# A change to a kernel

A Trainium2 kernel in Tile. Each change is traced through the code before it is run; then its result is given, and at the end why.

## The inputs

From the reference program:

~~~python
D_MODEL = 2048
BATCH = 1
SEQ = 1024
DEPTH = 1
GRID_W = 64
CTX_LEN = 256
N_MIXERS = 2
N_HEADS = 16
HEAD_DIM = D_MODEL // N_HEADS
NA_MAX_ROWS = 8
NA_COLS = 16
CONV_WIDTH = 3
N_EXPERTS = 16
EC_FACTOR = 2
D_FF_EXPERT = D_MODEL // 2
N_MOD = 6
RMS_EPS = 1e-6
NEG_INF = -1e30
N_CONV_LAYERS = (DEPTH + N_MIXERS - 1) // N_MIXERS
N_NA_LAYERS = DEPTH // N_MIXERS
kernel_name = "hybrid_shortconv_natten_ecmoe_dit"
_drawn_inputs = setup_inputs
def setup_inputs(seed: int = 0) -> dict:
    key = jax.random.key(seed)
    ks = jax.random.split(key, 20)
    D, F, E = D_MODEL, D_FF_EXPERT, N_EXPERTS
    nrm = jax.random.normal
    return {
        'x': nrm(ks[0], (BATCH, SEQ, D), jnp.float32),
        'c': nrm(ks[1], (BATCH, D), jnp.float32),
        'ctx': nrm(ks[2], (BATCH, CTX_LEN, D), jnp.float32),
        'c_ctx': nrm(ks[3], (D,), jnp.float32),
        'w_ada': nrm(ks[4], (DEPTH, D, N_MOD * D), jnp.float32) * (0.5 * D ** -0.5),
        'b_ada': nrm(ks[5], (DEPTH, N_MOD * D), jnp.float32) * 0.01,
        'norm_g': 1.0 + 0.02 * nrm(ks[6], (DEPTH, 2, D), jnp.float32),
        'conv_w_in': nrm(ks[7], (N_CONV_LAYERS, D, 3 * D), jnp.float32) * D ** -0.5,
        'conv_w': nrm(ks[8], (N_CONV_LAYERS, CONV_WIDTH, D), jnp.float32) * CONV_WIDTH ** -0.5,
        'conv_w_out': nrm(ks[9], (N_CONV_LAYERS, D, D), jnp.float32) * D ** -0.5,
        'attn_w_qkv': nrm(ks[10], (N_NA_LAYERS, D, 3 * D), jnp.float32) * D ** -0.5,
        'attn_w_out': nrm(ks[11], (N_NA_LAYERS, D, D), jnp.float32) * D ** -0.5,
        'attn_rpb': 0.1 * nrm(ks[12], (N_NA_LAYERS, N_HEADS, 2 * NA_MAX_ROWS - 1, 2 * NA_COLS - 1), jnp.float32),
        'w_router': nrm(ks[13], (DEPTH, D, E), jnp.float32) * D ** -0.5,
        'w1': nrm(ks[14], (DEPTH, E, D, F), jnp.float32) * D ** -0.5,
        'w3': nrm(ks[15], (DEPTH, E, D, F), jnp.float32) * D ** -0.5,
        'w2': nrm(ks[16], (DEPTH, E, F, D), jnp.float32) * F ** -0.5,
        'final_g': 1.0 + 0.02 * nrm(ks[17], (D,), jnp.float32),
    }
def setup_inputs(seed=0):
    import zlib
    import numpy as np
    out = dict(_drawn_inputs(seed))
    spreads = {}
    factors = {'b_ada': 3.645, 'norm_g': 3.933, 'final_g': 2.823}
    for name, (base, spread) in spreads.items():
        noise = np.random.default_rng([zlib.crc32(name.encode()), seed]).standard_normal(out[name].shape)
        drawn = base * np.exp(spread * noise) if base else spread * noise
        out[name] = __import__('jax').numpy.asarray(drawn.astype(out[name].dtype))
    for name, factor in factors.items():
        out[name] = (out[name] * factor).astype(out[name].dtype)
    return out
~~~

## The kernel

This version passes the check below. Parts that the changes do not touch are left out, as marked.

~~~python
from contextlib import ExitStack
import concourse.bass as bass
import concourse.tile as tile
from concourse import mybir
from concourse._compat import with_exitstack
F32 = mybir.dt.float32
F32R = mybir.dt.float32r
BF16 = mybir.dt.bfloat16
I32 = mybir.dt.int32
AF = mybir.ActivationFunctionType
OP = mybir.AluOpType
AX = mybir.AxisListType
P = 128
N = 1024
D = 2048
E = 16
F = 1024
CAP = 128
NC_ = N // P
KD = D // P
KF = F // P
EPS = 1e-6
NSLOT = 36
NPART = 10
def dram(t, offset, *dims):
    return bass.AP(tensor=t.tensor, offset=t.offset + offset, ap=[list(d) for d in dims])
@with_exitstack
def hybrid_layer(ctx: ExitStack, tc: tile.TileContext, x, c, w_ada, b_ada, norm_g, w_in, w_conv, w_out,
# ... lines 29 to 32 left out
    consts = ctx.enter_context(tc.tile_pool(name="consts", bufs=1))
    slots = ctx.enter_context(tc.tile_pool(name="slots", bufs=NSLOT))
    scratch = ctx.enter_context(tc.tile_pool(name="scratch", bufs=1, space=bass.MemoryType.DRAM))
    psum = ctx.enter_context(tc.tile_pool(name="psum", bufs=2, space=bass.MemoryType.PSUM))
    ctx.enter_context(tc.manual_schedule())
    def slot(dtype=F32, name="s"):
        return slots.tile([P, 1024], dtype, name=name, tag="s")
    def part(name):
        return slots.tile([P, 1024], F32R, name=name, tag="p", bufs=NPART)
    def acc_bank():
        return psum.tile([P, 512], F32, name="acc", tag="acc", bufs=6)
    def tr_bank():
        return psum.tile([P, 512], F32, name="tr", tag="tr", bufs=2)
    mm = nc.tensor.matmul
    def v3(t, b=128):
        return t.rearrange("p (a b) -> p a b", b=b)
    def split(raw, hi=None, lo=None):
        hi = part("hi") if hi is None else hi
        lo = part("lo") if lo is None else lo
        nc.scalar.copy(hi, raw)
        nc.vector.tensor_sub(lo, raw, hi.bitcast(F32))
        return hi, lo
    def rsqrt(y, v):
        nc.gpsimd.tensor_tensor(y, v, mhalf.to_broadcast([P, v.shape[1]]), op=OP.pow)
    ident = consts.tile([P, P], F32, name="ident")
    iot = consts.tile([P, P], F32, name="iot")
    nc.gpsimd.iota(iot, pattern=[[1, P]], base=0, channel_multiplier=-1, allow_small_or_imprecise_dtypes=True)
    nc.vector.tensor_scalar(ident, iot, 0.0, None, op0=OP.is_equal)
    before = consts.tile([P, P], BF16, name="before")
    nc.vector.tensor_scalar(before, iot, 0.0, None, op0=OP.is_gt)
    ones_b = consts.tile([P, P], BF16, name="ones_b")
    nc.vector.memset(ones_b, 1.0)
    ones = consts.tile([P, 1], F32, name="ones")
    nc.vector.memset(ones, 1.0)
    mhalf = consts.tile([P, 1], F32, name="mhalf")
    nc.vector.memset(mhalf, -0.5)
    slot_ids = iot
    nc.gpsimd.iota(slot_ids, pattern=[[1, P]], base=0, channel_multiplier=0, allow_small_or_imprecise_dtypes=True)
    work = ctx.enter_context(ExitStack())
    wp = work.enter_context(tc.tile_pool(name="work", bufs=2))
    rows = slot(name="rows")[:, :P]
    nc.scalar.dma_start(rows[0:16], dram(c, 0, [P, 16], [1, P]))
    nc.scalar.dma_start(rows[16:48], dram(norm_g, 0, [P, 32], [1, P]))
    nc.scalar.dma_start(rows[48:96], dram(w_conv, 0, [P, 48], [1, P]))
    nc.scalar.dma_start(rows[96:128], dram(b_ada, 0, [P, 32], [1, P]))
    wr = consts.tile([P, KD, E], F32, name="wr")
    nc.scalar.dma_start(wr, dram(w_router, 0, [E, P], [P * E, KD], [1, E]))
    ps = tr_bank()
    nc.tensor.transpose(ps[:, :P], rows, ident)
    cols = consts.tile([P, P], F32, name="cols")
    nc.vector.tensor_copy(cols, ps[:, :P])
    silu_c = consts.tile([P, KD], F32, name="silu_c")
    nc.scalar.activation(silu_c, cols[:, 0:16], AF.Silu)
    ng1, ng2 = cols[:, 16:32], cols[:, 32:48]
    ba1 = cols[:, 96:112]
    nc.vector.tensor_scalar(cols[:, 112:128], cols[:, 112:128], 1.0, None, op0=OP.add)
    ba2 = cols[:, 112:128]
    def wc(i, j):
        return cols[:, 48 + 16 * i + j:49 + 16 * i + j]
    rows2 = slot(name="rows2")[:16, :P]
    nc.scalar.dma_start(rows2, dram(final_g, 0, [P, 16], [1, P]))
    ps = tr_bank()
    nc.tensor.transpose(ps[:, :16], rows2, ident[:16, :16])
    fgc = consts.tile([P, KD], F32, name="fgc")
    nc.vector.tensor_copy(fgc, ps[:, :16])
    g2c = consts.tile([P, KD], F32, name="g2c")
    def spread(dst, col, b):
        ps = tr_bank()
        for i in range(4):
            nc.tensor.transpose(ps[:, i * P:(i + 1) * P], col[:, 4 * b + i:4 * b + i + 1].to_broadcast([P, P]), ident)
        nc.scalar.copy(dst, ps)
    G1 = consts.tile([P, KD], F32, name="G1")
    S1 = consts.tile([P, KD], F32, name="S1")
    G2 = consts.tile([P, KD], F32, name="G2")
    S2 = consts.tile([P, KD], F32, name="S2")
    ada1_acc, ada1_raw, ada1_n = {}, {}, [0]
    def load_ada1(upto):
        while ada1_n[0] < min(upto, 32):
            i = ada1_n[0]
            g, q = divmod(i, 4)
            ada1_raw[i] = []
            for m in range(2):
                t = slot(name="wa")
                nc.sync.dma_start(v3(t, 256), dram(w_ada, q * 4 * P * 6 * D + m * D + g * 256,
                                                   [6 * D, P], [P * 6 * D, 4], [1, 256]))
                ada1_raw[i].append(t)
            ada1_n[0] += 1
    def load_win(h):
        n, half = divmod(h, 2)
        j, part = divmod(n, 3)
        col = (2, 1, 0)[part] * D + j * P
        t = slot(name="wraw")
        nc.sync.dma_start(v3(t), dram(w_in, half * 8 * P * 3 * D + col, [3 * D, P], [P * 3 * D, 8], [1, P]))
        return t
    xcol = []
    for j in range(KD):
        t = slot(name="xcol")
        nc.sync.dma_start(v3(t), dram(x, j * P, [D, P], [P * D, NC_], [1, P]))
        xcol.append(t)
        if j % 2 and j < 12:
            load_ada1(j // 2 + 1)
    raws, whl = {}, {}
    hhi, hlo = [None] * KD, [None] * KD
    def win_split(h):
        whl[h] = split(raws.pop(h))
    def conv_in_mm(banks, h, k8, first, last):
        whi, wlo = whl[h]
        k = (h % 2) * 8 + k8
        ws, wl = whi[:, k8 * P:(k8 + 1) * P], wlo[:, k8 * P:(k8 + 1) * P]
        for i, (w, hh) in enumerate(((ws, hhi[k]), (ws, hlo[k]), (wl, hhi[k]))):
            for b in range(2):
                mm(banks[b], w, hh[:, b * 512:(b + 1) * 512], start=first and i == 0, stop=last and i == 2)
    banks = {}
    def conv_k(k):
        for n in range(3):
            conv_in_mm(banks[n], 2 * n + k // 8, k % 8, k == 0, k == KD - 1)
    def ada1_dve(i):
        g, q = divmod(i, 4)
        acc = ada1_acc[g]
        for kk in range(3 if q < 3 else 2):
            k = 4 * q + kk
            for m in range(2):
                w = v3(ada1_raw[i][m], 256)[:, kk]
                if k == 0:
                    nc.vector.tensor_scalar(acc[:, m], w, silu_c[:, k:k + 1], None, op0=OP.mult)
                else:
                    nc.vector.scalar_tensor_tensor(acc[:, m], w, silu_c[:, k:k + 1], acc[:, m],
                                                   op0=OP.mult, op1=OP.add)
    ada1_ps = {}
    def ada1_pe(i):
        g, q = divmod(i, 4)
        if q == 0:
            ada1_ps[g] = tr_bank()
        ps = ada1_ps[g]
        for kk in range(3 if q < 3 else 2, 4):
            k = 4 * q + kk
            for m in range(2):
                w = v3(ada1_raw[i][m], 256)[:, kk]
                for b in range(2):
                    mm(ps[:, 2 * m + b:2 * m + b + 1], w[:, b * P:(b + 1) * P], silu_c[:, k:k + 1],
                       start=q == 0 and m == 0 and b == 0, stop=False, skip_group_check=True)
    def hT(j):
        th = slot(name="hT")
        hi, lo = (part("hi"), part("lo")) if j < 2 else (slot(F32R, "hi"), slot(F32R, "lo"))
        nc.scalar.activation(hi, xT_t[j], AF.Identity, bias=S1[:, j:j + 1], scale=G1[:, j:j + 1])
        nc.scalar.activation(th, xT_t[j], AF.Identity, bias=S1[:, j:j + 1], scale=G1[:, j:j + 1])
        xT_t[j] = None
        hhi[j], hlo[j] = hi, lo
        return lambda: nc.vector.tensor_sub(lo, th, hi.bitcast(F32))
    ss = consts.tile([P, KD, NC_], F32, name="ss")
    xT_t = []
    def ada1_step(i):
        g, q = divmod(i, 4)
        if q == 0:
            ada1_acc[g] = wp.tile([P, 2, 256], F32, name="ada_acc")
        ada1_dve(i)
        ada1_pe(i)
        load_ada1(i + (7 if i < 12 else 4))
    def ada1_sum(g):
        acc, ps = ada1_acc.pop(g), ada1_ps[g]
        for m in range(2):
            for b in range(2):
                mm(ps[:, 2 * m + b:2 * m + b + 1], acc[:, m, b * P:(b + 1) * P], ones, start=False, stop=True,
                   skip_group_check=True)
    for j in range(KD):
        t = slot(name="xT")
        for b in range(2):
            ps = acc_bank()
            for i in range(4):
                nc.tensor.transpose(ps[:, i * P:(i + 1) * P], xcol[j][:, (4 * b + i) * P:(4 * b + i + 1) * P], ident)
            nc.scalar.copy(t[:, b * 512:(b + 1) * 512], ps)
        xT_t.append(t)
        sq = slot(name="sq")
        if j % 2:
            nc.scalar.activation(sq, xcol[j], AF.Square)
        else:
            nc.gpsimd.tensor_tensor(sq, xcol[j], xcol[j], op=OP.mult)
        nc.vector.tensor_reduce(ss[:, j], v3(sq), axis=AX.X, op=OP.add)
        xcol[j] = None
        if j % 2:
            ada1_step(j // 2)
            if j % 8 == 7:
                ada1_sum(j // 8)
    st = consts.tile([P, 3, NC_], F32, name="st")
    nc.vector.tensor_reduce(st[:, 0], ss.rearrange("p j c -> p c j"), axis=AX.X, op=OP.add)
    nc.vector.tensor_scalar(st[:, 1], st[:, 0], 1.0 / D, EPS, op0=OP.mult, op1=OP.add)
    rsqrt(st[:, 0], st[:, 1])
    rrow = slot(name="rrow")
    for b in range(2):
        ps = acc_bank()
        for i in range(4):
            nc.tensor.transpose(ps[:, i * P:(i + 1) * P],
                                st[:, 0, 4 * b + i:4 * b + i + 1].to_broadcast([P, P]), ident)
        nc.scalar.copy(rrow[:, b * 512:(b + 1) * 512], ps)
    for j in range(KD):
        if j < 2:
            nc.vector.tensor_mul(xT_t[j], xT_t[j], rrow)
        else:
            nc.gpsimd.tensor_tensor(xT_t[j], xT_t[j], rrow, op=OP.mult)
    banks = {n: [acc_bank(), acc_bank()] for n in range(3)}
    for n in range(3):
        raws[2 * n] = load_win(2 * n)
    lo_todo = []
    def ada1_finish(g):
        ps = ada1_ps.pop(g)
        d2 = slice(2 * g, 2 * g + 2)
        nc.vector.tensor_add(S1[:, d2], ps[:, 0:2], ba1[:, d2])
        nc.vector.tensor_add(G1[:, d2], ps[:, 2:4], ba2[:, d2])
        nc.vector.tensor_mul(G1[:, d2], G1[:, d2], ng1[:, d2])
        lo_todo.extend([hT(2 * g), hT(2 * g + 1)])
    ada1_finish(0)
    for n in range(3):
        win_split(2 * n)
    for g in range(2, 8):
        for q in range(4):
            ada1_step(4 * g + q)
            if q == 0:
                ada1_finish(g - 1)
            if q and lo_todo:
                lo_todo.pop(0)()
                if g == 2 and lo_todo and q > 1:
                    lo_todo.pop(0)()
            if q > 1:
                k = 2 * (g - 2) + q - 2
                conv_k(k)
                if k == 7:
                    for n in range(3):
                        whl.pop(2 * n)
                        raws[2 * n + 1] = load_win(2 * n + 1)
            if g == 6 and q == 0:
                for n in range(3):
                    win_split(2 * n + 1)
        ada1_sum(g)
    while lo_todo:
        lo_todo.pop(0)()
    ada1_finish(7)
    conv_k(12)
    conv_k(13)
    while lo_todo:
        lo_todo.pop(0)()
    for h in range(6, 9):
        raws[h] = load_win(h)
    for k in (14, 15):
        conv_k(k)
    mods = scratch.tile([1, D], F32, name="mods")
    ada_units = [(m, q) for m in (2, 3, 4, 5) for q in range(4)]
    ada_loads = [(u, kk) for u in range(len(ada_units)) for kk in range(8)]
    ada_raw, ada_acc = {}, {}
    def ada_load(i):
        if i >= len(ada_loads):
            return
        u, kk = ada_loads[i]
        m, q = ada_units[u]
        col = m * D + q * 512
        if kk == 0:
            a = wp.tile([P, 512], F32, name="ada_acc")
            nc.gpsimd.memset(a, 0.0)
            nc.gpsimd.dma_start(a[0:1], dram(b_ada, col, [512, 1], [1, 512]))
            ada_acc[u] = a
        t = slot(name="ada_raw").rearrange("p (a b) -> p a b", b=512)
        nc.sync.dma_start(t, dram(w_ada, kk * 2 * P * 6 * D + col, [6 * D, P], [P * 6 * D, 2], [1, 512]))
        ada_raw[i] = t
    def ada_use(i):
        if i < 0 or i >= len(ada_loads):
            return
        u, kk = ada_loads[i]
        m, q = ada_units[u]
        t, a = ada_raw.pop(i), ada_acc[u]
        for r in range(2):
            k = 2 * kk + r
            nc.vector.scalar_tensor_tensor(a, t[:, r], silu_c[:, k:k + 1], a, op0=OP.mult, op1=OP.add)
        if kk < 7:
            return
        ps = tr_bank()
        if m == 2:
            mm(ps[0:1], ones, a, start=True, stop=True)
            row = a[0:1]
            nc.scalar.copy(row, ps[0:1])
            nc.gpsimd.dma_start(mods[:, q * 512:(q + 1) * 512], row)
        else:
            for i in range(4):
                mm(ps[:, i:i + 1], a[:, i * P:(i + 1) * P], ones, start=True, stop=True)
            s = slice(4 * q, 4 * q + 4)
            if m in (3, 5):
                nc.vector.tensor_copy((S2 if m == 3 else g2c)[:, s], ps[:, :4])
            else:
                nc.vector.scalar_tensor_tensor(G2[:, s], ps[:, :4], 1.0, ng2[:, s], op0=OP.add, op1=OP.mult)
    zd = scratch.tile([KD, P, N], F32, name="zd")
    conv = {}
    def evac(n):
        j, part = divmod(n, 3)
        bk = banks.pop(n)
        if part == 0:
            u = slot(name="u")
            for b in range(2):
                nc.scalar.copy(u[:, b * 512:(b + 1) * 512], bk[b])
            conv[j] = u
        elif part == 1:
            u = conv[j]
            for b in range(2):
                s = slice(b * 512, (b + 1) * 512)
                nc.vector.tensor_mul(u[:, s], bk[b], u[:, s])
            t = slot(name="cv")
            nc.vector.tensor_scalar(t, u, wc(1, j), None, op0=OP.mult)
            nc.vector.scalar_tensor_tensor(t[:, 1:], u[:, :N - 1], wc(0, j), t[:, 1:], op0=OP.mult, op1=OP.add)
            nc.vector.scalar_tensor_tensor(t[:, :N - 1], u[:, 1:], wc(2, j), t[:, :N - 1], op0=OP.mult, op1=OP.add)
            conv[j] = t
        else:
            t = conv.pop(j)
            for b in range(2):
                s = slice(b * 512, (b + 1) * 512)
                nc.vector.tensor_mul(t[:, s], bk[b], t[:, s])
            nc.gpsimd.dma_start(zd[j], t)
    NH = 96
    LA = 4
    for n in range(3):
        whl.pop(2 * n + 1)
    for h in range(9, 6 + LA):
        raws[h] = load_win(h)
    for h in (6, 7):
        whl[h] = split(raws.pop(h), slot(F32R, "hi"), slot(F32R, "lo"))
    for n in range(3):
        evac(n)
    PARTS = ((0, 3), (3, 3), (6, 2))
    wo_seq = [(pt, q, kp) for pt in range(3) for q in range(4) for kp in range(8)]
    wraw, wo, zraw, zhl, xq_t = {}, {}, {}, {}, {}
    wo_n = [0, 0]
    def wo_load():
        i = wo_n[0]
        if i >= len(wo_seq):
            return
        pt, q, kp = wo_seq[i]
        t = slot(name="woraw")
        nc.sync.dma_start(v3(t, 512), dram(w_out, 2 * kp * P * D + q * 512, [D, P], [P * D, 2], [1, 512]))
        wraw[i] = t
        wo_n[0] += 1
    def wo_split():
        i = wo_n[1]
        if i >= len(wo_seq):
            return
        wo[wo_seq[i]] = split(wraw.pop(i))
        wo_n[1] += 1
    def zk(pt):
        return 1024 // (PARTS[pt][1] * P)
    def z_load(pt, i):
        c0, n = PARTS[pt]
        t = slot(name="zraw")[:, :zk(pt) * n * P]
        nc.sync.dma_start(v3(t, n * P), zd[i * zk(pt):(i + 1) * zk(pt), :, c0 * P:(c0 + n) * P]
                          .rearrange("k p t -> p k t"))
        zraw[pt, i] = t
    def z_split(pt, i):
        raw = zraw.pop((pt, i))
        w = zk(pt) * PARTS[pt][1] * P
        zhl[pt, i] = split(raw, slot(F32R, "hi")[:, :w], slot(F32R, "lo")[:, :w])
    def x_load(pt, q):
        c0, n = PARTS[pt]
        xq_t[pt, q] = []
        for i in range(0, n, 2):
            m = min(2, n - i)
            t = slot(name="xq")[:, :m * 512]
            nc.sync.dma_start(v3(t, 512), dram(x, (c0 + i) * P * D + q * 512, [D, P], [P * D, m], [1, 512]))
            xq_t[pt, q].append(t)
    pre = []
    for kp in range(7):
        pre.append((lambda kp=kp: z_load(0, kp)))
# ... lines 398 to 405 left out
    LAST = NH - 2
# ... lines 407 to 409 left out
    for h in range(6, NH):
        n, half = divmod(h, 2)
        if h + LA < NH:
            raws[h + LA] = load_win(h + LA)
        for _ in range(2):
            ada_load(na + 2)
            ada_use(na)
            na += 1
        if h + 2 < NH:
            win_split(h + 2)
        if half == 0:
            banks[n] = [acc_bank(), acc_bank()]
        for k8 in range(8):
            conv_in_mm(banks[n], h, k8, half == 0 and k8 == 0, half == 1 and k8 == 7)
            if h >= LAST:
                for _ in range(2):
                    if pre:
                        pre.pop(0)()
        whl.pop(h)
        if half:
            evac(n)
    while pre:
        pre.pop(0)()
    z_load(0, 7)
    work.close()
    mp = ctx.enter_context(tc.tile_pool(name="moe", bufs=2))
    p2 = ctx.enter_context(ExitStack())
    big = p2.enter_context(tc.tile_pool(name="big", bufs=2))
    wrp = consts.tile([P, KD, E], F32, name="wrp")
    nc.vector.tensor_tensor(wrp, wr, G2[:, :, None].to_broadcast([P, KD, E]), op=OP.mult)
    ps = tr_bank()
    for k in range(KD):
        mm(ps[:, :E], S2[:, k:k + 1].to_broadcast([P, P]), wr[:, k], start=k == 0, stop=k == KD - 1)
    rbias = consts.tile([P, E], F32, name="rbias")
    nc.vector.tensor_copy(rbias, ps[:, :E])
    g1b = [slot(name="g1b") for _ in range(2)]
    for i in range(2):
        nc.gpsimd.dma_start(g1b[i], mods[:, i * 1024:(i + 1) * 1024].to_broadcast([P, 1024]))
    x1d = [scratch.tile([N, 1024], F32, name=f"x1d{i}") for i in range(2)]
    accd = [scratch.tile([N, 1024], F32, name=f"accd{i}") for i in range(2)]
    def out_mm(bank, pt, i, q, k):
        kz, n = zk(pt), PARTS[pt][1]
        zh, zl = zhl[pt, k // kz]
        wh, wl = wo[pt, q, k // 2]
        zs = slice((k % kz) * n * P + i * P, (k % kz) * n * P + (i + 1) * P)
        ws = slice((k % 2) * 512, (k % 2 + 1) * 512)
        mm(bank, zh[:, zs], wh[:, ws], start=k == 0, stop=False)
        mm(bank, zh[:, zs], wl[:, ws], start=False, stop=False)
        mm(bank, zl[:, zs], wh[:, ws], start=False, stop=k == KD - 1)
    ss2 = consts.tile([P, NC_, 4], F32, name="ss2")
    r2 = consts.tile([P, NC_], F32, name="r2")
    aff = consts.tile([P, NC_, E], F32, name="aff")
    lg = consts.tile([P, 3, E], F32, name="lg")
    sm = consts.tile([P, 4, 4], F32, name="sm")
    lbank = {}
    def part_of(ch):
        pt = 0 if ch < 3 else 1 if ch < 6 else 2
        return pt, ch - PARTS[pt][0]
    def xblock(ch, q):
        pt, i = part_of(ch)
        return xq_t[pt, q][i // 2][:, (i % 2) * 512:(i % 2 + 1) * 512]
    def out_evac(bank, ch, q):
        t = big.tile([P, 512], F32, name="tmp")
        nc.vector.tensor_mul(t, bank, g1b[q // 2][:, (q % 2) * 512:(q % 2 + 1) * 512])
        xq = xblock(ch, q)
        nc.vector.tensor_add(xq, t, xq)
    def out_square(ch, q):
        t = big.tile([P, 512], F32, name="tmp")
        nc.scalar.activation(t, xblock(ch, q), AF.Square, accum_out=ss2[:, ch, q:q + 1])
    def x1_store(pt, q):
        c0, n = PARTS[pt]
        for dst in (x1d, accd):
            for i in range(0, n, 2):
                m = min(2, n - i)
                r0 = (c0 + i) * P
                nc.gpsimd.dma_start(dst[q // 2][r0:r0 + m * P, (q % 2) * 512:(q % 2 + 1) * 512]
                                    .rearrange("(c p) d -> p c d", p=P),
                                    v3(xq_t[pt, q][i // 2], 512))
    def out_transpose(ch, q):
        xq = xblock(ch, q)
        ps = tr_bank()
        for i in range(4):
            nc.tensor.transpose(ps[:, i * P:(i + 1) * P], xq[:, i * P:(i + 1) * P], ident)
        xT = big.tile([P, 512], F32, name="x1T")
        nc.scalar.copy(xT, ps)
        return xT
    def out_logits(ch, q, xT):
        pt, i0 = part_of(ch)
        if pt not in lbank:
            lbank[pt] = acc_bank()
        for i in range(4):
            k = 4 * q + i
            mm(lbank[pt][:, i0 * E:(i0 + 1) * E], xT[:, i * P:(i + 1) * P], wrp[:, k],
               start=i0 == 0 and k == 0, stop=k == KD - 1, skip_group_check=True)
    log_todo = []
    def router_step():
        if log_todo:
            out_logits(*log_todo.pop(0))
        if todo:
            t = todo.pop(0)
            log_todo.append((*t, out_transpose(*t)))
    warm = consts.tile([P, 1], F32, name="warm")
    def rms2(pt):
        c0, n = PARTS[pt]
        v = sm[:, 0, :n]
        nc.vector.tensor_reduce(v, ss2[:, c0:c0 + n], axis=AX.X, op=OP.add)
        nc.vector.tensor_scalar(v, v, 1.0 / D, EPS, op0=OP.mult, op1=OP.add)
        rsqrt(r2[:, c0:c0 + n], v)
        nc.scalar.activation(warm, ones, AF.Exp)
    def softmax(pt):
        c0, n = PARTS[pt]
        r = r2[:, c0:c0 + n, None].to_broadcast([P, n, E])
        l3 = lg[:, :n]
        a = aff[:, c0:c0 + n]
        m, d = sm[:, 2, :n], sm[:, 3, :n]
        nc.vector.tensor_mul(l3, lbank[pt][:, :n * E].rearrange("p (c e) -> p c e", e=E), r)
        nc.vector.tensor_add(l3, l3, rbias[:, None, :].to_broadcast([P, n, E]))
        nc.vector.tensor_reduce(m, l3, axis=AX.X, op=OP.max)
        nc.vector.tensor_sub(l3, l3, m[:, :, None].to_broadcast([P, n, E]))
        nc.scalar.activation(l3, l3, AF.Exp)
        nc.vector.tensor_reduce(d, l3, axis=AX.X, op=OP.add)
        nc.vector.reciprocal(d, d)
        nc.vector.tensor_mul(a, l3, d[:, :, None].to_broadcast([P, n, E]))
    best = {}
    def top_rounds(pt):
        c0, n = PARTS[pt]
        w = (n + (pt > 0)) * P
        def start():
            cand = mp.tile([E, 512], F32, name="cand", bufs=1)
            best[pt] = mp.tile([E, P], F32, name="best")
            if pt:
                nc.scalar.copy(cand[:, n * P:w], best[pt - 1])
            ps = tr_bank()
            for i in range(n):
                nc.tensor.transpose(ps[:E, i * P:(i + 1) * P], aff[:, c0 + i], ident)
            nc.scalar.copy(cand[:, :n * P], ps[:E, :n * P])
            best[pt, 0] = cand
        def one(r):
            m8, cand = best[pt][:, 8 * r:8 * r + 8], best[pt, 0][:, :w]
            nc.vector.max(m8, cand)
            if r < CAP // 8 - 1:
                nc.vector.match_replace(cand, m8, cand, -1.0)
        return [start] + [lambda r=r: one(r) for r in range(CAP // 8)]
    def wo_ready(key):
        while key not in wo:
            wo_load()
            wo_split()
    todo = []
    h2 = {}
    def out_part(pt, hooks):
        c0, n = PARTS[pt]
        kz = zk(pt)
        for q in range(4):
            if q < 3:
                x_load(pt, q + 1)
            elif pt < 2:
                x_load(pt + 1, 0)
            bk = [acc_bank() for _ in range(n)]
            nz = [0, 0]
            for k in range(KD):
                if k % 2 == 0:
                    if pt == 0 and q == 0 and k == 14:
                        z_split(0, 7)
                    wo_ready((pt, q, k // 2))
                    wo_load()
                    wo_split()
                if k % 2:
                    for i in range(n):
                        for kk in (k - 1, k):
                            out_mm(bk[i], pt, i, q, kk)
                if k % 3 == 2 or k == 15:
                    router_step()
                if k % 2 == 1:
                    wo.pop((pt, q, k // 2))
                if q == 3 and k % kz == kz - 1:
                    zhl.pop((pt, k // kz))
                    if pt < 2:
                        nn = KD // zk(pt + 1)
                        while nz[0] < nn and nz[0] * (KD // kz) <= (k // kz) * nn:
                            if nz[0] > nz[1]:
                                z_split(pt + 1, nz[1])
# ... lines 591 to 593 left out
                for f in hooks.get((q, k), ()):
                    f()
            if q == 3 and pt < 2:
                while nz[1] < KD // zk(pt + 1):
                    z_split(pt + 1, nz[1])
                    nz[1] += 1
            if pt == 2 and q == 3:
                out_evac(bk[0], c0, q)
                t0 = out_transpose(c0, q)
                out_square(c0, q)
                out_evac(bk[1], c0 + 1, q)
                out_square(c0 + 1, q)
                log_todo.extend([(c0, q, t0), (c0 + 1, q, out_transpose(c0 + 1, q))])
            else:
                for i in range(n):
                    out_evac(bk[i], c0 + i, q)
# ... lines 610 to 613 left out
    def up_chunks(e):
        for k in range(KD):
            for w in (w1, w3):
                chunks.append((w, e * D * F + k * P * F, F, k in (NAT if e else NAT0)))
    def down_chunks(e):
        for hf in range(2):
            for k in range(KF):
                chunks.append((w2, e * F * D + k * P * D + hf * 1024, D, False))
    NAT = (1, 3, 5, 7)
    NAT0 = (1, 3, 5, 7, 9, 11, 13, 15)
# ... lines 624 to 628 left out
    def is_nat(i):
        return chunks[i][3]
# ... lines 631 to 633 left out
    def c_load(pool=None):
        i = nload[0]
        if i >= len(chunks):
            return
        src, off, stride, _ = chunks[i]
        t = pool.tile([P, 1024], F32, name="craw", tag="e") if pool else slot(name="craw")
        nc.sync.dma_start(t, dram(src, off, [stride, P], [1, 1024]))
        craw[i] = t
        nload[0] += 1
    def c_split():
        i = nsplit[0]
        if i >= len(chunks):
            return
        if not is_nat(i):
            chl[i] = split(craw.pop(i))
        nsplit[0] += 1
    rows_e, rank_ps, rank_n = {}, {}, {}
    def rank_rows(e, c0, c1):
        if c0 == 0:
            rows_e[e] = slot(name="arow")
        for b in range(c0 // 4, (c1 + 3) // 4):
            lo, hi = max(c0, 4 * b), min(c1, 4 * b + 4)
            ps = tr_bank()
            for ch in range(lo, hi):
                nc.tensor.transpose(ps[:, (ch - 4 * b) * P:(ch - 4 * b + 1) * P],
                                    aff[:, ch, e:e + 1].to_broadcast([P, P]), ident)
            nc.scalar.copy(rows_e[e][:, lo * P:hi * P], ps[:, (lo - 4 * b) * P:(hi - 4 * b) * P])
    def rank_part(e, src, t0, t1):
        if e not in rank_ps:
            rank_ps[e] = acc_bank()
            rank_n[e] = 0
        ps, row = rank_ps[e], rows_e[e]
        a = aff[:, src, e:e + 1]
        g = slots.tile([P, 2048], BF16, name="cmp", tag="s")
        m = min(max(src + 1, t0), t1)
        if m > t0:
            nc.vector.tensor_scalar(g[:, t0 * P:m * P], row[:, t0 * P:m * P], a, None, op0=OP.is_lt)
        if t1 > m:
            nc.vector.tensor_scalar(g[:, m * P:t1 * P], row[:, m * P:t1 * P], a, None, op0=OP.is_le)
        own = t0 <= src < t1
        if own:
            nc.vector.scalar_tensor_tensor(g[:, N:N + P], row[:, src * P:(src + 1) * P], a, before,
                                           op0=OP.is_equal, op1=OP.mult)
        todo_mm = [(t, g[:, t * P:(t + 1) * P]) for t in range(t0, t1)]
        if own:
            todo_mm.append((src, g[:, N:N + P]))
        def count():
            for t, w in todo_mm:
                mm(ps[:, t:t + 1], w, ones_b[:, :1], start=rank_n[e] == 0, stop=True, skip_group_check=True)
                rank_n[e] += 1
        rank_todo.append(count)
    rank_todo = []
    def rank_flush():
        while rank_todo:
            rank_todo.pop(0)()
    K0, K1, K, SL = 5, 22, 24, 3
    K2, NR0 = 8, 3
    KG, KH = 12, 13
    def prefetch(n, limit):
        for _ in range(n):
            if nload[0] < limit:
                c_load()
# ... lines 696 to 703 left out
    for c_ in range(6):
# ... lines 705 to 712 left out
    aux = consts.tile([P, NC_, E, 6], F32R, name="aux")
    tok = consts.tile([P, NC_], F32, name="tok")
# ... lines 715 to 717 left out
    def aux_put(i, v):
        nc.gpsimd.tensor_copy(aux[:, :, :, i], v)
        nc.gpsimd.tensor_tensor(aux[:, :, :, i + 1], v, aux[:, :, :, i].bitcast(F32), op=OP.subtract)
# ... lines 721 to 729 left out
    thrb = consts.tile([P, E], F32, name="thrb")
    ge = consts.tile([P, 2, NC_, E], BF16, name="ge")
    need = consts.tile([P, E], F32, name="need")
    sel = consts.tile([P, NC_, E], F32, name="sel")
    pos_all = consts.tile([P, NC_, E], F32, name="pos_all")
    def place_1():
        ps = tr_bank()
        nc.tensor.transpose(ps[:, :E], best[2][:, CAP - 1:CAP].to_broadcast([E, P]), ident[:E, :E])
        nc.vector.tensor_copy(thrb, ps[:, :E])
        tb = thrb[:, None, :].to_broadcast([P, NC_, E])
        nc.vector.tensor_tensor(ge[:, 0], aff, tb, op=OP.is_gt)
        nc.vector.tensor_tensor(ge[:, 1], aff, tb, op=OP.is_equal)
# ... lines 742 to 761 left out
    def select(e):
# ... lines 763 to 768 left out
        ps = tr_bank()
# ... lines 770 to 774 left out
        inf = mp.tile([P, 4], F32, name="inf", bufs=4)
        idx = mp.tile([P, 1], I32, name="idx", bufs=4)
# ... lines 777 to 780 left out
    def half_rows(name):
        return slot(name=name)
    def gather(e):
        idx = info[e][1]
        xg[e] = [half_rows("xg") for _ in range(2)]
        for hf in range(2):
            nc.gpsimd.indirect_dma_start(out=xg[e][hf], out_offset=None, in_=x1d[hf][:, :],
                                         in_offset=bass.IndirectOffsetOnAxis(ap=idx[:, :1], axis=0))
    def gathered(e, hf):
        g = xg[e][hf]
        if e:
            nc.scalar.activation(g, g, AF.Copy, scale=info[e][0][:, 3:4])
        else:
            nc.vector.tensor_scalar(g, g, info[e][0][:, 3:4], None, op0=OP.mult)
    xe = {}
    def xe_part(e, b, quick=False):
        if b == 0:
            xe[e] = []
        if b % 2 == 0:
            xe[e].append([slot(name="xe"), slot(F32R, "hi"), slot(F32R, "lo")])
        t, hi, lo = xe[e][b // 2]
        g = xg[e][b // 2]
        ps = tr_bank()
# ... lines 804 to 825 left out
        split(t[:, s], hi[:, s], lo[:, s])
    def use_chunk(i, banks, sf, sh, sl, first, last):
        if is_nat(i):
            w = craw.pop(i)
            for b in range(2):
                mm(banks[b], sf, w[:, b * 512:(b + 1) * 512], start=first, stop=last)
            return
        wh, wl = chl.pop(i)
        for w, a, f, l in ((wh, sh, first, False), (wl, sh, False, False), (wh, sl, False, last)):
            for b in range(2):
                mm(banks[b], a, w[:, b * 512:(b + 1) * 512], start=f, stop=l)
    hmid, hT2 = {}, {}
    def gate_up(e, ab, ub):
        hm = slot(name="hm")
        for b in range(2):
            s = slice(b * 512, (b + 1) * 512)
            nc.scalar.activation(hm[:, s], ab[b], AF.Silu)
            nc.vector.tensor_mul(hm[:, s], ub[b], hm[:, s])
        hmid[e] = hm
    def hid_part(e, b):
        if b == 0:
            hT2[e] = (slot(F32R, "hh"), slot(F32R, "hl"))
        hh, hl = hT2[e]
        hm = hmid[e]
        ps = tr_bank()
        for i in range(4):
            nc.tensor.transpose(ps[:, i * P:(i + 1) * P], hm[:, (4 * b + i) * P:(4 * b + i + 1) * P], ident)
        s = slice(b * 512, (b + 1) * 512)
        nc.scalar.copy(hh[:, s], ps)
        nc.vector.tensor_sub(hl[:, s], ps, hh[:, s].bitcast(F32))
    step = [0]
    def kcap(i):
        return 30 if i < 32 else 28 if i < 64 else K
    def next_chunk():
        i = step[0]
        step[0] += 1
        while nsplit[0] <= min(i + SL, len(chunks) - 1):
            c_split()
        for _ in range(2):
            if nload[0] - i < kcap(i):
                c_load()
        return i
    def seg_up(e, hooks):
        ab = [acc_bank() for _ in range(2)]
        ub = [acc_bank() for _ in range(2)]
        for k in range(KD):
            t, xh, xl = xe[e][k // 8]
            s = slice((k % 8) * P, (k % 8 + 1) * P)
            for bk in (ab, ub):
                use_chunk(next_chunk(), bk, t[:, s], xh[:, s], xl[:, s], k == 0, k == KD - 1)
            for f in hooks.get(k, ()):
                f()
        xe.pop(e)
        gate_up(e, ab, ub)
    def seg_down(e, hooks, emit):
        hh, hl = hT2[e]
        for hf in range(2):
            yb = [acc_bank() for _ in range(2)]
            for k in range(KF):
                s = slice(k * P, (k + 1) * P)
                use_chunk(next_chunk(), yb, None, hh[:, s], hl[:, s], k == 0, k == KF - 1)
                for f in hooks.get(8 * hf + k, ()):
                    f()
            emit(hf, yb)
        hT2.pop(e)
    def y_evac(e, hf, yb):
        y = half_rows("y")
        for b in range(2):
            s = slice(b * 512, (b + 1) * 512)
            nc.vector.scalar_tensor_tensor(y[:, s], yb[b], info[e][0][:, 2:3], g2b[hf][:, s], op0=OP.mult, op1=OP.mult)
        return y
    def down_scatter(e, hooks):
        def emit(hf, yb):
            y = y_evac(e, hf, yb)
            nc.gpsimd.indirect_dma_start(out=accd[hf][:, :],
                                         out_offset=bass.IndirectOffsetOnAxis(ap=info[e][1][:, :1], axis=0),
                                         in_=y, in_offset=None, compute_op=OP.add)
        seg_down(e, hooks, emit)
    rank_rows(0, 6, 8)
    for c_ in (6, 7, 0, 1, 2, 3, 4, 5):
# ... lines 906 to 909 left out
    fin = ctx.enter_context(tc.tile_pool(name="fin", bufs=2))
    gather(0)
    rounds = top_rounds(2)
    for _ in range(SL):
        c_split()
    for _ in range(NR0):
        rounds.pop(0)()
    for _ in range(2):
# ... lines 918 to 920 left out
    def up_hooks(e):
        h = {k: [] for k in range(KD)}
        if e < E:
            h[8].append(lambda: select(e))
            h[KG].append(lambda: gather(e))
        h[KH].append(lambda: hid_part(e - 2, 0))
        h[KH + 1].append(lambda: hid_part(e - 2, 1))
        return h
# ... lines 929 to 942 left out
    g2b = [fin.tile([P, 1024], F32, name="g2b", tag="e") for _ in range(2)]
# ... lines 944 to 954 left out
    L = E - 1
# ... lines 956 to 959 left out
    def oht_part(b):
        ps = tr_bank()
        for i in range(4):
            nc.tensor.transpose(ps[:, i * P:(i + 1) * P], oh_t[L][:, (4 * b + i) * P:(4 * b + i + 1) * P].bitcast(F32), ident)
        nc.scalar.copy(oht[:, b * 512:(b + 1) * 512], ps)
# ... lines 965 to 971 left out
    def res_load(ch):
        for hf in range(2):
            res[ch, hf] = slot(name="fin")
            nc.sync.dma_start(res[ch, hf], accd[hf][ch * P:(ch + 1) * P, :])
    sf = consts.tile([P, NC_, 8], F32, name="sf")
    yhl, ylast = {}, []
    def last_mm(bk, ch, hf, first):
        yh, yl = yhl[hf]
        o = oht[:, ch * P:(ch + 1) * P]
        for b in range(2):
            s = slice(b * 512, (b + 1) * 512)
            mm(bk[b], o, yh[:, s], start=first, stop=False)
            mm(bk[b], o, yl[:, s], start=False, stop=True)
    def combine_0(ch):
        bk = [acc_bank() for _ in range(2)]
        last_mm(bk, ch, 0, True)
        t = res[ch, 0]
        for b in range(2):
            s = slice(b * 512, (b + 1) * 512)
            nc.vector.tensor_add(t[:, s], bk[b], t[:, s])
        sq = slot(name="sq")
        nc.scalar.activation(sq, t, AF.Square, accum_out=sf[:, ch, 0:1])
    def combine_1(ch):
        bk = [acc_bank() for _ in range(2)]
        for b in range(2):
            mm(bk[b], ident, res[ch, 1][:, b * 512:(b + 1) * 512], start=True, stop=False)
        last_mm(bk, ch, 1, False)
        sq = slot(name="sq")
        for b in range(2):
            nc.scalar.activation(sq[:, b * 512:(b + 1) * 512], bk[b], AF.Square, accum_out=sf[:, ch, 1 + b:2 + b])
        mid[ch] = bk
    def stats(ch):
        f = sf[:, ch]
        nc.vector.tensor_reduce(f[:, 3:4], f[:, 0:3], axis=AX.X, op=OP.add)
        nc.vector.tensor_scalar(f[:, 3:4], f[:, 3:4], 1.0 / D, EPS, op0=OP.mult, op1=OP.add)
        rsqrt(f[:, 4:5], f[:, 3:4])
    def finish_0(ch):
        r, bk = sf[:, ch, 4:5], mid.pop(ch)
        t0, t1 = res[ch, 0], res[ch, 1]
        nc.vector.scalar_tensor_tensor(t0, t0, r, fg[0], op0=OP.mult, op1=OP.mult)
        for b in range(2):
            s = slice(b * 512, (b + 1) * 512)
            nc.scalar.activation(t1[:, s], bk[b], AF.Copy, scale=r)
        store(ch, 0)
    def finish_1(ch):
        t1 = res[ch, 1]
        if ch < NC_ - 2:
            nc.gpsimd.tensor_tensor(t1, t1, fg[1], op=OP.mult)
        else:
            nc.vector.tensor_mul(t1, t1, fg[1])
        store(ch, 1)
    def store(ch, hf):
        nc.sync.dma_start(out[ch * P:(ch + 1) * P, hf * 1024:(hf + 1) * 1024], res[ch, hf])
    def last_emit(hf, yb):
        if hf == 0:
            ylast.append(y_evac(L, hf, yb))
            return
        y, yh, yl = slot(name="y"), part("hi"), part("lo")
        for b in range(2):
            s = slice(b * 512, (b + 1) * 512)
            nc.vector.scalar_tensor_tensor(y[:, s], yb[b], info[L][0][:, 2:3], g2b[hf][:, s], op0=OP.mult, op1=OP.mult)
            split(y[:, s], yh[:, s], yl[:, s])
        yhl[hf] = yh, yl
    def split_first():
        yhl[0] = split(ylast.pop())
# ... lines 1037 to 1053 left out
_INS = ["x", "c", "w_ada", "b_ada", "norm_g", "conv_w_in", "conv_w", "conv_w_out", "w_router", "w1", "w3", "w2",
        "final_g"]
def kernel(**inputs):
# ... lines 1057 to 1061 left out
    for name in _INS:
        a = np.ascontiguousarray(inputs[name])
        arrays[name] = a
        args.append(nc.dram_tensor(name, a.shape, mybir.dt.from_np(a.dtype), kind="ExternalInput").ap())
    o = nc.dram_tensor("out", (1, N, D), F32, kind="ExternalOutput").ap()
# ... lines 1067 to 1071 left out
~~~

## The check

Each version is built for the chip and then run in the instruction-level simulator with its race detector on. The run must end, and the outputs must be finite and agree with the reference within bounds. A version can fail by a data race, a semaphore race, a deadlock, NaN or inf, wrong values, a read of memory that it has not written, or a refusal by the build. The simulator fills memory that was never written with NaN and refuses most reads of bytes that still belong to an earlier tile. Tile gives a tile its slot at its first write; tiles of one tag take their slots in the order in which the code first writes them, while other ready work may be reordered; a deadlock over slots is found when the kernel is built.

## Change 1, to the kernel above

~~~diff
--- before.py
+++ after.py
@@ -105,17 +105,15 @@
     S1 = consts.tile([P, KD], F32, name="S1")
     G2 = consts.tile([P, KD], F32, name="G2")
     S2 = consts.tile([P, KD], F32, name="S2")
-    ada1_acc, ada1_raw, ada1_n = {}, {}, [0]
+    ada1_acc, ada1_ps, ada1_raw, ada1_n = {}, {}, {}, [0]
     def load_ada1(upto):
-        while ada1_n[0] < min(upto, 32):
+        while ada1_n[0] < min(upto, 64):
             i = ada1_n[0]
-            g, q = divmod(i, 4)
-            ada1_raw[i] = []
-            for m in range(2):
-                t = slot(name="wa")
-                nc.sync.dma_start(v3(t, 256), dram(w_ada, q * 4 * P * 6 * D + m * D + g * 256,
-                                                   [6 * D, P], [P * 6 * D, 4], [1, 256]))
-                ada1_raw[i].append(t)
+            g, r = divmod(i, 8)
+            t = slot(name="wa")
+            nc.sync.dma_start(t.rearrange("p (a m b) -> p a m b", a=2, m=2),
+                              dram(w_ada, 2 * r * P * 6 * D + g * 256, [6 * D, P], [P * 6 * D, 2], [D, 2], [1, 256]))
+            ada1_raw[i] = t
             ada1_n[0] += 1
     def load_win(h):
         n, half = divmod(h, 2)
@@ -124,13 +122,12 @@
         t = slot(name="wraw")
         nc.sync.dma_start(v3(t), dram(w_in, half * 8 * P * 3 * D + col, [3 * D, P], [P * 3 * D, 8], [1, P]))
         return t
-    xcol = []
-    for j in range(KD):
-        t = slot(name="xcol")
-        nc.sync.dma_start(v3(t), dram(x, j * P, [D, P], [P * D, NC_], [1, P]))
-        xcol.append(t)
-        if j % 2 and j < 12:
-            load_ada1(j // 2 + 1)
+    xrow = []
+    for c_ in range(NC_):
+        xrow.append([slot(name="xrow") for _ in range(2)])
+        for hf in range(2):
+            nc.sync.dma_start(xrow[c_][hf], x[c_ * P:(c_ + 1) * P, hf * 1024:(hf + 1) * 1024])
+    load_ada1(8)
     raws, whl = {}, {}
     hhi, hlo = [None] * KD, [None] * KD
     def win_split(h):
@@ -143,137 +140,108 @@
             for b in range(2):
                 mm(banks[b], w, hh[:, b * 512:(b + 1) * 512], start=first and i == 0, stop=last and i == 2)
     banks = {}
-    def conv_k(k):
-        for n in range(3):
-            conv_in_mm(banks[n], 2 * n + k // 8, k % 8, k == 0, k == KD - 1)
-    def ada1_dve(i):
-        g, q = divmod(i, 4)
-        acc = ada1_acc[g]
-        for kk in range(3 if q < 3 else 2):
-            k = 4 * q + kk
-            for m in range(2):
-                w = v3(ada1_raw[i][m], 256)[:, kk]
-                if k == 0:
-                    nc.vector.tensor_scalar(acc[:, m], w, silu_c[:, k:k + 1], None, op0=OP.mult)
-                else:
-                    nc.vector.scalar_tensor_tensor(acc[:, m], w, silu_c[:, k:k + 1], acc[:, m],
-                                                   op0=OP.mult, op1=OP.add)
-    ada1_ps = {}
-    def ada1_pe(i):
-        g, q = divmod(i, 4)
-        if q == 0:
+    def conv_k(k, n):
+        if n not in banks:
+            banks[n] = [acc_bank(), acc_bank()]
+        conv_in_mm(banks[n], 2 * n + k // 8, k % 8, k == 0, k == KD - 1)
+        if k % 8 == 7:
+            whl.pop(2 * n + k // 8)
+    def ada1_step(i):
+        g, r = divmod(i, 8)
+        if r == 0:
+            ada1_acc[g] = wp.tile([P, 512], F32, name="ada_acc")
             ada1_ps[g] = tr_bank()
-        ps = ada1_ps[g]
-        for kk in range(3 if q < 3 else 2, 4):
-            k = 4 * q + kk
-            for m in range(2):
-                w = v3(ada1_raw[i][m], 256)[:, kk]
-                for b in range(2):
-                    mm(ps[:, 2 * m + b:2 * m + b + 1], w[:, b * P:(b + 1) * P], silu_c[:, k:k + 1],
-                       start=q == 0 and m == 0 and b == 0, stop=False, skip_group_check=True)
-    def hT(j):
-        th = slot(name="hT")
-        hi, lo = (part("hi"), part("lo")) if j < 2 else (slot(F32R, "hi"), slot(F32R, "lo"))
-        nc.scalar.activation(hi, xT_t[j], AF.Identity, bias=S1[:, j:j + 1], scale=G1[:, j:j + 1])
-        nc.scalar.activation(th, xT_t[j], AF.Identity, bias=S1[:, j:j + 1], scale=G1[:, j:j + 1])
-        xT_t[j] = None
-        hhi[j], hlo[j] = hi, lo
-        return lambda: nc.vector.tensor_sub(lo, th, hi.bitcast(F32))
-    ss = consts.tile([P, KD, NC_], F32, name="ss")
-    xT_t = []
-    def ada1_step(i):
-        g, q = divmod(i, 4)
-        if q == 0:
-            ada1_acc[g] = wp.tile([P, 2, 256], F32, name="ada_acc")
-        ada1_dve(i)
-        ada1_pe(i)
-        load_ada1(i + (7 if i < 12 else 4))
+        acc, ps = ada1_acc[g], ada1_ps[g]
+        t = ada1_raw.pop(i).rearrange("p (a m) -> p a m", a=2)
+        on_pe = r in ADA_PE
+        for a in range(2 - on_pe):
+            k = 2 * r + a
+            if k == 0:
+                nc.vector.tensor_scalar(acc, t[:, a], silu_c[:, k:k + 1], None, op0=OP.mult)
+            else:
+                nc.vector.scalar_tensor_tensor(acc, t[:, a], silu_c[:, k:k + 1], acc, op0=OP.mult, op1=OP.add)
+        if on_pe:
+            k = 2 * r + 1
+            for b in range(4):
+                mm(ps[:, b:b + 1], t[:, 1, b * P:(b + 1) * P], silu_c[:, k:k + 1],
+                   start=r == ADA_PE[0] and b == 0, stop=False, skip_group_check=True)
+        load_ada1(i + 1 + LA1)
+    ADA_PE = (1, 3, 5, 7)
+    LA1 = 9
     def ada1_sum(g):
         acc, ps = ada1_acc.pop(g), ada1_ps[g]
-        for m in range(2):
-            for b in range(2):
-                mm(ps[:, 2 * m + b:2 * m + b + 1], acc[:, m, b * P:(b + 1) * P], ones, start=False, stop=True,
-                   skip_group_check=True)
-    for j in range(KD):
-        t = slot(name="xT")
-        for b in range(2):
-            ps = acc_bank()
-            for i in range(4):
-                nc.tensor.transpose(ps[:, i * P:(i + 1) * P], xcol[j][:, (4 * b + i) * P:(4 * b + i + 1) * P], ident)
-            nc.scalar.copy(t[:, b * 512:(b + 1) * 512], ps)
-        xT_t.append(t)
-        sq = slot(name="sq")
-        if j % 2:
-            nc.scalar.activation(sq, xcol[j], AF.Square)
-        else:
-            nc.gpsimd.tensor_tensor(sq, xcol[j], xcol[j], op=OP.mult)
-        nc.vector.tensor_reduce(ss[:, j], v3(sq), axis=AX.X, op=OP.add)
-        xcol[j] = None
-        if j % 2:
-            ada1_step(j // 2)
-            if j % 8 == 7:
-                ada1_sum(j // 8)
-    st = consts.tile([P, 3, NC_], F32, name="st")
-    nc.vector.tensor_reduce(st[:, 0], ss.rearrange("p j c -> p c j"), axis=AX.X, op=OP.add)
-    nc.vector.tensor_scalar(st[:, 1], st[:, 0], 1.0 / D, EPS, op0=OP.mult, op1=OP.add)
-    rsqrt(st[:, 0], st[:, 1])
-    rrow = slot(name="rrow")
-    for b in range(2):
-        ps = acc_bank()
-        for i in range(4):
-            nc.tensor.transpose(ps[:, i * P:(i + 1) * P],
-                                st[:, 0, 4 * b + i:4 * b + i + 1].to_broadcast([P, P]), ident)
-        nc.scalar.copy(rrow[:, b * 512:(b + 1) * 512], ps)
-    for j in range(KD):
-        if j < 2:
-            nc.vector.tensor_mul(xT_t[j], xT_t[j], rrow)
-        else:
-            nc.gpsimd.tensor_tensor(xT_t[j], xT_t[j], rrow, op=OP.mult)
-    banks = {n: [acc_bank(), acc_bank()] for n in range(3)}
-    for n in range(3):
-        raws[2 * n] = load_win(2 * n)
-    lo_todo = []
+        for b in range(4):
+            mm(ps[:, b:b + 1], acc[:, b * P:(b + 1) * P], ones, start=False, stop=True, skip_group_check=True)
     def ada1_finish(g):
         ps = ada1_ps.pop(g)
         d2 = slice(2 * g, 2 * g + 2)
         nc.vector.tensor_add(S1[:, d2], ps[:, 0:2], ba1[:, d2])
         nc.vector.tensor_add(G1[:, d2], ps[:, 2:4], ba2[:, d2])
         nc.vector.tensor_mul(G1[:, d2], G1[:, d2], ng1[:, d2])
-        lo_todo.extend([hT(2 * g), hT(2 * g + 1)])
-    ada1_finish(0)
-    for n in range(3):
-        win_split(2 * n)
-    for g in range(2, 8):
-        for q in range(4):
-            ada1_step(4 * g + q)
-            if q == 0:
+    hT_todo = {}
+    def hT(j):
+        th = slot(name="hT")
+        hi, lo = (part("hi"), part("lo")) if j < 2 else (slot(F32R, "hi"), slot(F32R, "lo"))
+        nc.scalar.activation(hi, xT[j], AF.Identity, bias=S1[:, j:j + 1], scale=G1[:, j:j + 1])
+        nc.scalar.activation(th, xT[j], AF.Identity, bias=S1[:, j:j + 1], scale=G1[:, j:j + 1])
+        hhi[j], hlo[j] = hi, lo
+        hT_todo[j] = lambda: nc.vector.tensor_sub(lo, th, hi.bitcast(F32))
+    ss = consts.tile([P, NC_, 4], F32, name="ss")
+    xT = [slot(name="xT") for _ in range(KD)]
+    for c_ in range(NC_ + 1):
+        if c_ < NC_:
+            for hf in range(2):
+                sq = slot(name="sq")
+                nc.scalar.activation(sq, xrow[c_][hf], AF.Square, accum_out=ss[:, c_, hf:hf + 1])
+            v, r1 = ss[:, c_, 2:3], ss[:, c_, 3:4]
+            nc.vector.tensor_add(v, ss[:, c_, 0:1], ss[:, c_, 1:2])
+            nc.vector.tensor_scalar(v, v, 1.0 / D, EPS, op0=OP.mult, op1=OP.add)
+            rsqrt(r1, v)
+            for hf in range(2):
+                nc.vector.tensor_scalar(xrow[c_][hf], xrow[c_][hf], r1, None, op0=OP.mult)
+        if c_:
+            s = slice((c_ - 1) * P, c_ * P)
+            for q in range(4):
+                ps = acc_bank()
+                for i in range(4):
+                    k = (4 * q + i) % 8
+                    nc.tensor.transpose(ps[:, i * P:(i + 1) * P], xrow[c_ - 1][q // 2][:, k * P:(k + 1) * P], ident)
+                for i in range(4):
+                    if q < 2:
+                        nc.scalar.copy(xT[4 * q + i][:, s], ps[:, i * P:(i + 1) * P])
+                    else:
+                        nc.vector.tensor_copy(xT[4 * q + i][:, s], ps[:, i * P:(i + 1) * P])
+            xrow[c_ - 1] = None
+    def win_load3(half):
+        for n in range(3):
+            raws[2 * n + half] = load_win(2 * n + half)
+    win_load3(0)
+    for g in range(10):
+        for r in range(8):
+            if g < 8:
+                ada1_step(8 * g + r)
+            if r == 1 and 0 < g < 9:
+                ada1_sum(g - 1)
                 ada1_finish(g - 1)
-            if q and lo_todo:
-                lo_todo.pop(0)()
-                if g == 2 and lo_todo and q > 1:
-                    lo_todo.pop(0)()
-            if q > 1:
-                k = 2 * (g - 2) + q - 2
-                conv_k(k)
+                for j in (2 * g - 2, 2 * g - 1):
+                    hT(j)
+            if r in (3, 5) and 0 < g < 9:
+                j = 2 * g - 2 + r // 5
+                hT_todo.pop(j)()
+            if g == 1 and 2 <= r < 5:
+                win_split(2 * r - 4)
+            if g == 4 and r == 7:
+                win_load3(1)
+            if 2 <= g and 1 <= r < 4:
+                k = 2 * (g - 2) + 1
+                conv_k(k, r - 1)
                 if k == 7:
-                    for n in range(3):
-                        whl.pop(2 * n)
-                        raws[2 * n + 1] = load_win(2 * n + 1)
-            if g == 6 and q == 0:
-                for n in range(3):
-                    win_split(2 * n + 1)
-        ada1_sum(g)
-    while lo_todo:
-        lo_todo.pop(0)()
-    ada1_finish(7)
-    conv_k(12)
-    conv_k(13)
-    while lo_todo:
-        lo_todo.pop(0)()
-    for h in range(6, 9):
-        raws[h] = load_win(h)
-    for k in (14, 15):
-        conv_k(k)
+                    win_split(2 * r - 1)
+            if 0 < g < 9 and 5 <= r:
+                conv_k(2 * (g - 1), r - 5)
+        if g == 8:
+            for h in range(6, 9):
+                raws[h] = load_win(h)
     mods = scratch.tile([1, D], F32, name="mods")
     ada_units = [(m, q) for m in (2, 3, 4, 5) for q in range(4)]
     ada_loads = [(u, kk) for u in range(len(ada_units)) for kk in range(8)]
@@ -345,8 +313,6 @@
             nc.gpsimd.dma_start(zd[j], t)
     NH = 96
     LA = 4
-    for n in range(3):
-        whl.pop(2 * n + 1)
     for h in range(9, 6 + LA):
         raws[h] = load_win(h)
     for h in (6, 7):
~~~

### Trace

1. The hunks, in order.
- Hunk 1: `load_ada1` now issues 64 loads, one tag "s" slot each, viewed `p a m b` (2×2×256). Hunk 2: `xcol` becomes `xrow`, 16 "s" slots of token rows, followed by `load_ada1(8)`.
- Hunk 3, first half: `conv_k(k, n)` takes its "acc" banks lazily and pops `whl`. `ada1_step` uses a [P, 512] `ada_acc` and a "tr" bank. `ss` becomes [P, 8, 4]. Sixteen `xT` slots are filled one 128-column block per `c_` through "acc" banks.
- Hunk 3, second half: a `g` in 0..9, `r` in 0..7 loop reorders `ada1_sum`, `hT`, `win_split` and `conv_k`.
- Hunk 4: three `whl.pop(2 * n + 1)` are removed.

2. Do the adaLN indices match? Load `i = 8g + r` has offset `2 * r * P * 6 * D + g * 256`; `a` steps one 128-row block, `m` steps D columns. So `t[:, a]` is row block `k = 2r + a`, with 256 shift columns and then 256 scale columns. For i = 63 the blocks are 14 and 15 and the columns reach 2047 + D, inside `w_ada`. VectorE takes every even k and k = 1, 5, 9, 13; TensorE takes k = 3, 7, 11, 15. All 16 are covered once. Columns b = 0, 1 are shift and b = 2, 3 scale, as `ps[:, 0:2]` and `ps[:, 2:4]` expect.

3. Are the PSUM flags right? `start=r == ADA_PE[0] and b == 0` fires at r = 1, b = 0. The Trainium skill, "PSUM — Partial Sum Buffer", states that such a matmul clears the written-bits of the whole bank and that later matmuls overwrite where the bit is clear. Columns 1 to 3 are therefore overwritten at r = 1 and added to afterwards, `ada1_sum` included. Tag "tr" has 2 banks: `ada1_ps[g]` is first written at r = 1, while `ada1_ps[g - 1]` is read out by `ada1_finish` in the same trip. Two banks, and two `ada_acc` buffers, suffice.

4. Who writes the new names? `ss[:, c_, 0:2]` comes from the two `accum_out` activations, column 2 from `tensor_add`, column 3 from `rsqrt`, an SBUF-only GpSimd op. Each `xT[j]` gets block `c_ - 1` for `c_` = 1..8, all 1024 columns, before `hT(j)`. For q = 2, `k = 8 % 8 = 0` of `xrow[..][1]` is feature block 8 and lands in `xT[8]`. Each `ps` bank is read by one engine only: ScalarE for q < 2, VectorE otherwise. The slice `x[c_ * P:(c_ + 1) * P, ...]` needs a 2-D `x`; the lines that would drop the batch axis are left out. The new `w_ada` load has four dims, and the Trainium skill does not say what limit the build sets there. Both points stay open.

5. Tag "s" in the first loop, `NSLOT = 36`. First writes in code order: `rows`, `rows2`, 16 `xrow`, 8 `wa`, `sq` twice at `c_` = 0, `sq` twice at `c_` = 1, `xT[0]`..`xT[15]` at `c_` = 1, then `sq` at `c_` = 2.
- `rows` and `rows2` are freed by their transposes; each `sq` has no reader and is freed after its activation.
- The 8 `wa` tiles are read only in `ada1_step`, which stands after this loop.
- At `c_` = 1 the 16 transposes of `xrow[0]` fill 4 of the 6 "acc" banks and free 2 slots: 14 + 8 = 22 held.
- `xT[0]`..`xT[13]` take the other 14 slots: 36 held. `xT[14]` and `xT[15]` wait.

6. Can anything free a slot for them? `xrow[1]` was scaled at `c_` = 1, before the copies. Its transposes at `c_` = 2 need four banks, and five are free once q = 0, 1, 2 are copied. Granting that TensorE runs ahead, both `xrow[1]` tiles are freed and `xT[14]`, `xT[15]` are written. The count is now 12 `xrow` + 8 `wa` + 16 `xT` = 36 again.

7. Next in tag order is `sq = slot(name="sq")` at `c_` = 2. It needs a 37th slot.
- `xrow[2]` is freed only by its transposes, which follow the scaling by `r1`, which follows this very activation through `accum_out=ss[:, c_, hf:hf + 1]`. `xrow[3]`..`xrow[7]` need later `sq` tiles.
- `xT[j]` is freed only by `hT(j)`, which needs all eight blocks.
- `wa[0]` is freed by two VectorE ops in `ada1_step(0)`. Their inputs are ready, so this is the one way out. In code order they stand behind `nc.vector.tensor_add(v, ss[:, c_, 0:1], ss[:, c_, 1:2])` of `c_` = 2, which waits on the stuck activation. The PSUM page cited above states that the VectorE queue is strict FIFO, and the kernel is traced under `tc.manual_schedule()`.

In the written order the cycle closes: `sq` waits for a slot, the slot waits for `ada1_step(0)`, which waits behind an op that waits for `sq`. The removed block avoided this: it held 16 + 12 = 28, added one `xT` per trip while freeing one `xcol`, and called `ada1_step(j // 2)` inside the loop. The new loop has no such call.

8. The `g`, `r` loop, should it be reached. `conv_k(2 * (g - 1), r - 5)` runs at r = 5..7 and needs `hlo[2g - 2]`, written at r = 3. The odd `k = 2 * (g - 2) + 1` runs at r = 1..3 and needs `hlo[2g - 3]`, written at r = 5 of the trip before. The sequence is k = 0 (g = 1), 1 and 2 (g = 2), up to 14 (g = 8) and 15 (g = 9), ascending per bank pair, with start at 0 and stop at 15. Six "acc" banks are held, equal to `bufs=6`.

9. Tag "p", `NPART = 10`: `hT(0)` and `hT(1)` hold 4, `win_split` of 0, 2, 4 at g = 1 holds 6. At g = 5, `conv_k(7, r - 1)` is the last reader of `whl[0]`, `whl[2]`, `whl[4]`, and `win_split(2 * r - 1)` reuses those pairs before k = 8 at r = 5. The raws 1, 3, 5 were loaded at g = 4, r = 7. `whl` 1, 3, 5 are popped at k = 15, which accounts for hunk 4; those pops carried no waits.

10. Tag "s" at the tightest later trip, g = 5, r = 1: 12 hi/lo + 8 `xT` + 9 `wa` + 3 `wraw` = 32. `hT(8)` adds 2 and frees 1, `hT(9)` peaks at 35. At g = 6 the base is 16 + 6 + 9 = 31, with a peak of 34 or 35. Both stay under 36.

11. Weighing. Indices, flags and the later slot counts hold. The first loop demands 37 slots of tag "s" at `c_` = 2 against 36, and in the written order every release lies behind the waiting `sq`. The one escape is `ada1_step(0)` being moved ahead of earlier VectorE work, against the manual schedule. The rank of `x` and the four-dim load could be refused earlier, but no printed line shows that. The forecast is a deadlock over slots, found when the kernel is built.

Verdict before the run: it deadlocks (chance of passing: 22 in 100).

### Result

The version deadlocked.

~~~text
DeadlockException: Deadlock detected!
Tile sq_228 (needed by I-229, InstActivation from kernel.py::195) is waiting for a slot of tag 's' of pool 'slots' (bufs=36); all of that tag's slots are held by wa_141, wa_143, wa_145, wa_147, wa_149, wa_151, wa_153, wa_155, xT_158, xT_159, xT_160, xT_161, xT_162, xT_163, xT_164, xT_165, xT_166, xT_167, xT_168, xT_169, xT_170, xT_171, xT_172, xT_173, xrow_117, xrow_118, xrow_121, xrow_122, xrow_125, xrow_126, xrow_129, xrow_130, xrow_133, xrow_134, xrow_137, xrow_138.
If the tiles on a line above must be live at the same time, raise bufs= for their tag or give some of them another tag.
  line 1033, in kernel: with tile.TileContext(nc) as tc:
~~~

## Trying a fix

Step 7 found it. `sq_228` is the first `sq` at `c_` = 2; the message's holders are its 12 `xrow`, 8 `wa` and 16 `xT`, exactly 36. `load_ada1(8)` set this off; a repair must leave room for two `sq` before `ada1_step(0)`.

~~~diff
--- before.py
+++ after.py
@@ -128,5 +128,5 @@
         for hf in range(2):
             nc.sync.dma_start(xrow[c_][hf], x[c_ * P:(c_ + 1) * P, hf * 1024:(hf + 1) * 1024])
-    load_ada1(8)
+    load_ada1(4)
     raws, whl = {}, {}
     hhi, hlo = [None] * KD, [None] * KD
~~~

Four early `wa` make the worst count at `c_` = 2 equal to 14 + 4 + 16 + 2 = 36, even before `xrow[1]` is freed; later trips hold less. `ada1_step(0)` then loads up to index 10, giving 16 + 10 + 3 = 29 at most. The later peak stays at about 35 in trip `g` = 5. The remaining risk is a fault after scheduling that the deadlock hid, such as a race or wrong values; the traced indices and flags make that less likely. Chance of passing: 85 in 100.

The patched version was refused by the build.

~~~text
ValueError: Unable to balance aps with more than 3 dims for APs wa_141 and w_ada with shapes [128, 4, 1, 256] and [128, 2, 2, 256]; aps [[1024, 128], [256, 4], [1, 1], [1, 256]] and [[12288, 128], [1572864, 2], [2048, 2], [1, 256]]
  Generated at kernel.py:114
  line 1033, in kernel: with tile.TileContext(nc) as tc:
~~~

### A second try, on top of the first

The message has moved from the slots to a refusal of one load, so the deadlock of the first try no longer stops the build; the new fault, left open in step 4, was hidden behind it. The `w_ada` load in `load_ada1` has a source with steps 12288, 1572864, 2048 and 1 over counts 128, 2, 2 and 256. None of these can be merged: 2048 is not 2 * 1572864, and 256 columns do not fill a step of 2048. That makes four dims, and the message allows three. The change set it off by joining two row blocks and two modulations in one `dma_start`. A repair can issue transfers of three dims into the same layout; one transfer per row block `a` does this and leaves `ada1_step` alone. The other printed loads that the change adds have two dims.

~~~diff
--- before.py
+++ after.py
@@ -112,6 +112,7 @@
             g, r = divmod(i, 8)
             t = slot(name="wa")
-            nc.sync.dma_start(t.rearrange("p (a m b) -> p a m b", a=2, m=2),
-                              dram(w_ada, 2 * r * P * 6 * D + g * 256, [6 * D, P], [P * 6 * D, 2], [D, 2], [1, 256]))
+            for a in range(2):
+                nc.sync.dma_start(v3(t[:, a * 512:(a + 1) * 512], 256),
+                                  dram(w_ada, (2 * r + a) * P * 6 * D + g * 256, [6 * D, P], [D, 2], [1, 256]))
             ada1_raw[i] = t
             ada1_n[0] += 1
~~~

Each source now has the three dims 128, 2 and 256, and each half of `wa` receives row block `2 * r + a` with its shift columns before its scale columns, as `ada1_step` reads them. No slot is added, so the count of at most 36 stands. Twice as many transfers fill each tile. A fault that only shows when the simulator runs is the remaining risk; the traced indices make it small. Chance of passing: 86 in 100.

The patched version passed the check.

The run confirms that the two patches together pass; the version was not run on a chip. The patch cures both faults, giving up four early `wa` loads and the single `dma_start` per `wa`. Corrections: "up to index 10" should be index 9, as `load_ada1(10)` stops there; and "2048 is not 2 * 1572864" tests the wrong pair: merging needs 1572864 = 2 * 2048, which does not hold either. That a repair "must leave room for two `sq`" asks for more than the count shows: by step 5 each `sq` is freed after its own activation, so one free slot could serve both in turn. Only the version with room for two was run.

## Why change 1 failed

Two rules decide it. From the code and the first message: a tile holds its slot until its last use, so some holder must be releasable without the tile that waits, with the order of the work on each engine counted in. The old loop kept to this with one `xT` per trip and `ada1_step` inside it. From the second message: a load whose dims cannot be merged may have at most three; the old `w_ada` load kept one modulation per transfer.

On a chip. The build stops while the instructions are being ordered, so no program exists and nothing reaches a chip.

The trace in hindsight. Steps 5 to 7 decided the first failure, and their count holds. The result settles step 7's doubt: `ada1_step(0)` was not moved ahead of the waiting `sq`. Step 4's doubt on the rank of `x` rested on left-out lines; the patched version keeps that slice and passes. Its other doubt, the four-dim `w_ada` load, was a real second fault. Step 11 thought that such a refusal could come earlier; it showed only once the deadlock was gone. Steps 8 to 10 concern lines that the patched version keeps unchanged.

To carry over. When a change lets more tiles of one pool tag live at once, as here by preloading and by output tiles that are filled block by block, count the slots held at each first write in code order, short-lived scratch such as `sq` included. At a count equal to `bufs`, check whether any holder's last use can run without the waiting tile, including, where the written order is kept as under `tc.manual_schedule()` here, the work that stands ahead of it on its engine. Count the dims of each new load, after merging, as well: a deadlock can hide a refusal.
